# A change to a kernel

A Trainium2 kernel in Tile for eight cores. Each change is traced through the code before it is run; then its result is given, and at the end why.

## The inputs

From the reference program:

~~~python
D_MODEL = 1024
BATCH = 1
SEQ = 512
DEPTH = 2
RW_HEADS = 8
RW_HEAD_DIM = 64
RW_WIDTH = RW_HEADS * RW_HEAD_DIM
RW_DECAY_RANK = 64
RW_ICLR_RANK = 64
RW_GATE_RANK = 160
RW_GN_EPS = 64e-5
RW_PROJ = 3 * RW_WIDTH + RW_DECAY_RANK + RW_ICLR_RANK + RW_GATE_RANK
SC_WIDTH = 512
SC_CONV = 3
SC_PROJ = 3 * SC_WIDTH
AB_PROJ = RW_PROJ + SC_PROJ
AB_OUT_IN = RW_WIDTH + SC_WIDTH
DIL_PATTERNS = ((128, 1), (512, 4), (2048, 16))
N_GROUPS = 3
DIL_HEADS = 8
DIL_HEAD_DIM = 64
DIL_WIDTH = DIL_HEADS * DIL_HEAD_DIM
DIL_PROJ = N_GROUPS * 3 * DIL_WIDTH
BLOCK = 128
N_BUCKETS = 32
MAX_DISTANCE = 2048
D_FF = 4 * D_MODEL
N_EVEN = (DEPTH + 1) // 2
N_ODD = DEPTH // 2
DEEPNORM_ALPHA = (2 * DEPTH) ** 0.25
DEEPNORM_BETA = (8 * DEPTH) ** -0.25
LN_EPS = 1e-5
kernel_name = 'hybrid_rwkv7_shortconv_dilated_attn_trunk'
_drawn_inputs = setup_float32
def setup_float32(seed: int = 0) -> dict:
    key = jax.random.key(0)
    ks = iter(jax.random.split(key, 32))
    D = D_MODEL
    def nrm(shape, s):
        return s * jax.random.normal(next(ks), shape, jnp.float32)
    return {
        'x': nrm((BATCH, SEQ, D), 1.0),
        'c': nrm((BATCH, D), 1.0),
        'ada_w': nrm((DEPTH, D, 6 * D), 0.1 * D ** -0.5),
        'ada_b': nrm((DEPTH, 6 * D), 0.01),
        'ln_g': 1.0 + nrm((DEPTH, 2, D), 0.02),
        'ln_b': nrm((DEPTH, 2, D), 0.02),
        'ab_w_in': nrm((N_EVEN, D, AB_PROJ), D ** -0.5),
        'rw_mu': jax.random.uniform(next(ks), (N_EVEN, RW_PROJ), jnp.float32),
        'rw_w0': -2.0 + nrm((N_EVEN, RW_WIDTH), 1.0),
        'rw_w_up': nrm((N_EVEN, RW_DECAY_RANK, RW_WIDTH), RW_DECAY_RANK ** -0.5),
        'rw_a0': nrm((N_EVEN, RW_WIDTH), 0.5),
        'rw_a_up': nrm((N_EVEN, RW_ICLR_RANK, RW_WIDTH), RW_ICLR_RANK ** -0.5),
        'rw_g_up': nrm((N_EVEN, RW_GATE_RANK, RW_WIDTH), RW_GATE_RANK ** -0.5),
        'rw_k_k': 0.85 + nrm((N_EVEN, RW_WIDTH), 0.05),
        'rw_k_a': 1.0 + nrm((N_EVEN, RW_WIDTH), 0.05),
        'rw_r_k': nrm((N_EVEN, RW_HEADS, RW_HEAD_DIM), 0.1),
        'rw_lnx_g': 1.0 + nrm((N_EVEN, RW_WIDTH), 0.02),
        'rw_lnx_b': nrm((N_EVEN, RW_WIDTH), 0.02),
        'sc_conv_w': nrm((N_EVEN, SC_CONV, SC_WIDTH), SC_CONV ** -0.5),
        'ab_w_out': nrm((N_EVEN, AB_OUT_IN, D), DEEPNORM_BETA * AB_OUT_IN ** -0.5),
        'dil_w_qkv': nrm((N_ODD, D, DIL_PROJ), D ** -0.5),
        'dil_w_out': nrm((N_ODD, DIL_WIDTH, D), DEEPNORM_BETA * DIL_WIDTH ** -0.5),
        'rel_bias': nrm((N_BUCKETS, N_GROUPS * DIL_HEADS), 0.5),
        'mlp_w1': nrm((DEPTH, D, D_FF), D ** -0.5),
        'mlp_w2': nrm((DEPTH, D_FF, D), DEEPNORM_BETA * D_FF ** -0.5),
    }
def setup_float32(seed=0):
    import zlib
    import numpy as np
    out = dict(_drawn_inputs(seed))
    spreads = {}
    factors = {'ada_b': 4.023,
     'rw_w_up': 4.352,
     'rw_k_k': 123.112,
     'rw_k_a': 6.986,
     'rw_lnx_g': 77.726,
     'rw_lnx_b': 79.554}
    for name, (base, spread) in spreads.items():
        noise = np.random.default_rng([zlib.crc32(name.encode()), seed]).standard_normal(out[name].shape)
        drawn = base * np.exp(spread * noise) if base else spread * noise
        out[name] = jnp.asarray(drawn.astype(out[name].dtype))
    for name, factor in factors.items():
        out[name] = (out[name] * factor).astype(out[name].dtype)
    return out
def setup_inputs():
    return {k: jnp.asarray(v).astype(jnp.bfloat16) for k, v in setup_float32(0).items()}
~~~

## The kernel

This version passes the check below. Parts that the changes do not touch are left out, as marked.

~~~python
import math
from contextlib import ExitStack
import numpy as np
import ml_dtypes
import concourse.bass as bass
from concourse import mybir
from concourse.kernels.custom_comms.mesh import tile_mesh_allgather_device, tile_mesh_alltoall_device
F32 = mybir.dt.float32
BF = mybir.dt.bfloat16
U16 = mybir.dt.uint16
ALU = mybir.AluOpType
ACT = mybir.ActivationFunctionType
AX = mybir.AxisListType
GROUPS = [list(range(8))]
W8 = ("core_a", "core_b", "hbm")
ALPHA = 4.0 ** 0.25
LN_EPS = 1e-5
GN_EPS = 64e-5
NEG = -1.0e30
CDEC = math.exp(-0.5) / 2.0
SPANS = ((128, 1), (128, 4), (128, 16))
def input_shard_spec():
# ... lines 23 to 39 left out
def _bucket(dist):
    exact = 16
    d = np.maximum(dist, 1).astype(np.float32)
    logd = np.log(d / np.float32(exact)) / np.float32(math.log(2048 / exact))
    large = np.minimum(exact + (logd * np.float32(exact)).astype(np.int32), 31)
    return np.where(dist < exact, dist, large)
# ... lines 46 to 65 left out
def kernel(tc, ins, outs):
    nc = tc.nc
    PE, V, S, G, SY = nc.tensor, nc.vector, nc.scalar, nc.gpsimd, nc.sync
# ... lines 69 to 82 left out
    hv = nc.dram_tensor("hvec", [3, 512], BF, kind="Internal")
    with ExitStack() as stack:
        sb = stack.enter_context(tc.sbuf_pool(name="sb", bufs=1))
        psp = stack.enter_context(tc.psum_pool(name="psp", bufs=8))
        phase = ExitStack()
        pool = [phase.enter_context(tc.sbuf_pool(name="rw", bufs=1))]
        def T(shape, dt, name, tag=None, bufs=None):
            return pool[0].tile(shape, dt, name=name, tag=tag or name, bufs=bufs)
        def P(shape, dt, name):
            return sb.tile(shape, dt, name=name)
        def PS(name, dt=F32):
            return psp.tile([128, 512 if dt == F32 else 1024], dt, name=name, tag="ps")
        def mm(out, lhsT, rhs, start=True, stop=True):
            return PE.matmul(out, lhsT, rhs, start=start, stop=stop, skip_group_check=True)
        flip = [0]
        def ev(out, in_):
            flip[0] ^= 1
            if flip[0]:
                S.copy(out, in_)
            else:
                V.tensor_copy(out, in_)
        ENG = mybir.EngineType
        sched = tc.manual_schedule(engines={ENG.PE, ENG.Activation, ENG.DVE, ENG.SP})
        sched.__enter__()
        win = ins["ab_w_in"][0].rearrange("(k p) n -> p k n", p=128)
        rmu = ins["rw_mu"]
        ccol = T([128, 1], BF, "ccol")
        SY.dma_start(out=ccol[:], in_=ins["c"][0].rearrange("(p a) -> p a", a=1))
        cb = P([128, 448], BF, "cb")
        S.dma_start(out=cb[:, 0:128], in_=c_bf[:, 0:128])
        ident, anti = cb[:, 0:128], cb[:, 128:256]
        bdones, bdC = cb[:, 256:384], cb[:, 384:448]
        ada1 = T([128, 2048], BF, "ada1")
        SY.dma_start(out=ada1[:], in_=ins["ada_w"][0, :, 0:2048])
        adab_r = T([96, 128], BF, "adab_r")
        SY.dma_start(out=adab_r[:], in_=ins["ada_b"][:, :].flatten().rearrange("(a p) -> a p", p=128))
        xn = T([128, 4, 1024], BF, "xn")
        for a in range(4):
            SY.dma_start(out=xn[:, a, :], in_=ins["x"][0, a * 128:(a + 1) * 128, :])
        S.preload_act_table_set("exp_and_others")
        vrow = T([16, 128], BF, "vrow")
        G.memset(vrow[:], 0.0)
        def dup(row, src):
            return (
                row.rearrange("a (b p) -> a b p", b=2),
                src.unsqueeze(1).to_broadcast([1, 2, 64]),
            )
        G.dma_start(out=vrow[3:5, :], in_=rmu[0, 1536:1792].rearrange("(a p) -> a p", p=128))
# ... lines 131 to 155 left out
        csg = T([128, 1], F32, "csg")
        V.tensor_scalar(csg[:], cth[:], 0.5, 0.5, ALU.mult, ALU.add)
        cT = P([128, 1], BF, "cT")
        V.tensor_mul(cT[:], csg[:], ccol[:])
        def gemv(w, n, p, o_):
            for m in range(n):
                mm(p[:, o_ + m:o_ + m + 1], w[:, m * 128:(m + 1) * 128], cT[:])
# ... lines 163 to 168 left out
        def behind(dma, inst):
            tc.add_manual_dep(
                dma.ins, inst.ins.name,
                mybir.DependencyInfo(mybir.DependencyClass.Sync, mybir.DependencyReason.DATA),
                reason="bulk loads follow the exchange",
            )
# ... lines 175 to 224 left out
        for a in range(4):
            if a == 1:
                PE.transpose(p[:, 0:96], adab_r[:], ident[0:96, 0:96])
            for k in range(8):
                PE.transpose(
                    pxt[k // 2][:, k % 2 * 512 + a * 128:k % 2 * 512 + (a + 1) * 128],
                    xn[:, a, k * 128:(k + 1) * 128],
                    ident,
                )
        pvr = PS("p_vr", BF)
        PE.transpose(pvr[:, 0:16], vrow[:], ident[0:16, 0:16])
        adab = P([128, 96], F32, "adab")
        V.tensor_copy(adab[:], p[:, 0:96])
# ... lines 238 to 242 left out
        KS = (0, 5, 1, 6, 2, 3, 7, 4)
        uT = T([128, 8, 512], BF, "uT")
        for k in KS:
# ... lines 246 to 248 left out
            else:
                V.tensor_scalar(uT[:, k, :], px, mod0[:, 8 + k:9 + k], mod0[:, k:k + 1], ALU.mult, ALU.add)
        vec = T([128, 24], F32, "vec")
        V.tensor_copy(vec[:, 0:16], pvr[:, 0:16])
        omu = T([128, 6], F32, "omu")
        V.tensor_scalar(omu[:], vec[:, 0:6], -1.0, 1.0, ALU.mult, ALU.add)
        hvc = T([128, 5], F32, "hvc")
        V.tensor_scalar_mul(hvc[:, 0:2], vec[:, 6:8], 0.5)
        V.tensor_scalar_mul(hvc[:, 2:3], vec[:, 9:10], 0.5)
        V.tensor_scalar(hvc[:, 3:4], vec[:, 9:10], -0.5, 1.0, ALU.mult, ALU.add)
        V.tensor_scalar_mul(hvc[:, 4:5], vec[:, 8:9], -1.0)
        def pmm(lhs, n, name):
            p = PS("p_" + name)
            for k in KS:
                mm(p[0:n, :], lhs(k), uT[:, k, :], k == 0, k == 4)
            return p
        def mixa(p, n, idx, name):
            o = T([128, 512], BF, "mix_" + name)
            S.activation(o[0:n, :], p[0:n, :], ACT.Identity, scale=omu[0:n, idx:idx + 1])
            return o
        def mixb(o, p, n, idx):
            V.scalar_tensor_tensor(
                o[0:n, 1:512], p[0:n, 0:511], vec[0:n, idx:idx + 1], o[0:n, 1:512], ALU.mult, ALU.add
            )
        def mixs(o, p, idx, name):
            s_ = T([128, 256], BF, "spl_" + name)
            V.tensor_copy(s_[0:64, 0:1], o[0:64, 0:1])
            V.scalar_tensor_tensor(
                s_[0:64, 1:256], p[0:64, 0:255], vec[0:64, idx:idx + 1], o[0:64, 1:256], ALU.mult, ALU.add
            )
            V.scalar_tensor_tensor(
                s_[64:128, :], p[0:64, 255:511], vec[0:64, idx:idx + 1], o[0:64, 256:512], ALU.mult, ALU.add
            )
            return s_
        HV = ((0, 64), (64, 128))
        def split_mm(p, lhsT, rhs):
            for h, (lo, hi) in enumerate(HV):
                mm(p[lo:hi, 0:256], lhsT, rhs[:, h * 256:(h + 1) * 256])
        def c2(ap):
            return ap.rearrange("p (c t) -> p c t", c=2)
        fillers = []
        def fill(n=None):
            for _ in range(len(fillers) if n is None else min(n, len(fillers))):
                fillers.pop(0)()
# ... lines 293 to 302 left out
        thz = T([128, 256], F32, "thz")
        mkb = mixa(p_kb, 128, 1, "kb")
        S.activation(thz[:], pz[:, 0:256], ACT.Tanh, bias=hvc[:, 0:1], scale=0.5)
        tha = T([128, 256], BF, "tha")
        S.activation(tha[:], pa_[:, 0:256], ACT.Tanh, bias=hvc[:, 1:2], scale=0.5)
        S.preload_act_table_set("natural_log_exp_and_others")
        p_rh = pmm(lambda k: wA[:, k, 0, :], 128, "rh")
        kS = mixs(mkb, p_kb, 1, "k")
        kkr = T([128, 256], BF, "kkr")
        V.tensor_scalar_mul(kkr[:], kS[:], hvc[:, 4:5])
        ksq = T([128, 256], BF, "ksq")
        V.tensor_mul(ksq[:], kkr[:], kkr[:])
        V.tensor_tensor_scan(Lx[:, 1:257], thz[:], onesf[:], 0.0, ALU.add, ALU.add)
        pss = PS("p_ss")
        mm(pss[:, 0:256], bdones, ksq[:])
        p_vc = pmm(lambda k: wA[:, k, 2, :], 128, "vc")
        pv2 = PS("p_v2", BF)
        PE.transpose(pv2[:, 0:8], vrow2[:], ident[0:8, 0:8])
        Lc = T([128, 2, 129], F32, "Lc")
        l0 = Lx[:, :]
# ... lines 323 to 325 left out
        lss = T([128, 256], F32, "lss")
        S.activation(lss[:], pss[:, 0:256], ACT.Ln, bias=epsc[:, 3:4])
        rn = T([128, 256], F32, "rn")
        S.activation(rn[:], lss[:], ACT.Exp, scale=-0.5)
        E = T([128, 2, 129], BF, "E")
        S.activation(E[:], Lc[:], ACT.Exp, scale=-CDEC)
        Ei = T([128, 2, 128], BF, "Ei")
        S.activation(Ei[:], Lc[:, :, 1:129], ACT.Exp, scale=CDEC)
        nic = T([128, 256], BF, "nic")
        V.tensor_scalar(nic[:], tha[:], -0.5, -0.5, ALU.mult, ALU.add)
        nkk = T([128, 256], BF, "nkk")
        V.scalar_tensor_tensor(nkk[:], rn[:], 1e12, kkr[:], ALU.min, ALU.mult)
        AR = T([128, 2, 2, 128], BF, "AR")
        bb = T([128, 256], BF, "bb")
        V.tensor_mul(bb[:], nic[:], nkk[:])
        V.tensor_mul(AR[:, :, 0, :], c2(nkk[:]), E[:, :, 0:128])
        Bt = T([128, 256], BF, "Bt")
        V.tensor_mul(c2(Bt[:]), c2(bb[:]), Ei[:])
        mrh = mixa(p_rh, 128, 0, "rh")
        mvc = mixa(p_vc, 128, 2, "vc")
        rvc = T([64, 520], BF, "raw_vc")
        G.memset(rvc[:, 0:1], 0.0)
        S.copy(rvc[:, 1:513], p_vc[0:64, :])
        kmod = T([128, 256], BF, "kmod")
        G.tensor_scalar(kmod[:], tha[:], hvc[:, 2:3], hvc[:, 3:4], ALU.mult, ALU.add)
        kh = T([128, 256], BF, "kh")
        G.tensor_mul(kh[:], kmod[:], kS[:])
        Kt = T([128, 256], BF, "Kt")
        G.tensor_mul(c2(Kt[:]), c2(kh[:]), Ei[:])
        bdCm = T([64, 64], BF, "bdCm")
        G.tensor_scalar_mul(bdCm[:], bdC[0:64, :], vec[0:64, 2:3])
        p_gx = PS("p_gx")
        def gx(k, q):
            o_, n_ = (1, 128) if q == 0 else (0, 129)
            t0_ = q * 128 + o_ - 1
            mm(
                p_gx[q * 32:(q + 1) * 32, o_:129], w_lr[:, k, 256:288], uT[:, k, t0_:t0_ + n_],
                k == 0, k == 4,
            )
        def Z(name, w=256):
            t = T([128, w], BF, name)
            G.memset(t[:], 0.0)
            return t[:].rearrange("p (c t) -> p c t", c=2)
        Nd = [Z(f"Nd{h}") for h in range(2)]
        NdT = [Z(f"NdT{h}") for h in range(2)]
        No, AakT = [None, None], [None, None]
        def below(h, src, name, pat, base, mult):
            raw = T([128, 2, 128], BF, f"{name}_raw{h}")
            S.copy(raw[:], src)
            o = T([128, 2, 128], BF, f"{name}{h}")
            sh = [128, 2] + [n for _, n in pat[1:]]
            v = lambda t: t[:].rearrange("p c (a b) -> p c a b", b=16) if len(pat) == 3 else t[:]
            G.affine_select(v(o), v(raw), pat, ALU.is_ge, 0.0, base=base, channel_multiplier=mult)
            return o
        def causal(h, src):
            raw = T([128, 4, 128], BF, f"Ar_raw{h}")
            S.copy(raw[:], src)
            o = T([128, 2, 2, 128], BF, f"ArT{h}")
            G.affine_select(o[:].rearrange("p c a t -> p (c a) t"), raw[:], [[0, 4], [1, 128]], ALU.is_ge, 0.0, base=0, channel_multiplier=-1)
            return o[:, :, 0, :], o[:, :, 1, :]
        def mb(j):
            return mk[:, j, :].unsqueeze(1).to_broadcast([128, 2, 128])
        def hp(t, h):
            return t[HV[h][0]:HV[h][1]]
        def sigm(o, ge, m_, n):
            return [
                lambda: S.activation(ge, m_, ACT.Exp, scale=-1.0),
                lambda: S.activation(ge, ge, ACT.Ln, bias=epsc[0:n, 2:3]),
                lambda: S.activation(o, ge, ACT.Exp, scale=-1.0),
            ]
        def prod(name, h, lhs, rhs, add=None, eng=None):
            p = PS("p_" + name)
            o = T([128, 2, 128], BF, f"{name}{h}")
            for c in range(2):
                d = p[:, c * 128:(c + 1) * 128]
                mm(d, lhs[:, c, :], rhs[:, c, :], True, add is None)
                if add is not None:
                    mm(d, ident, add[:, c, :], False, True)
            (V.tensor_copy if eng else S.copy)(o[:], p[:, 0:256].rearrange("p (c t) -> p c t", c=2))
            return o
        R2 = (0, 1)
        N2, N2T, N4, N4T, D2T, N8, D3T, DT = ([None, None] for _ in range(8))
        Q, QT, X0, Q2, Q2T, X1, Q4T, X2, X3 = ([None, None] for _ in range(9))
        gs0 = T([128, 512], BF, "gs0")
        gs1 = T([128, 128], BF, "gs1")
        ge0 = T([128, 512], F32, "ge0")
        ge1 = T([128, 128], F32, "ge1")
        pbs = [PS("p_gb") for _ in R2]
        pns = [PS("p_n") for _ in R2]
        for h in R2:
            A_, B_ = hp(AR, h), hp(Bt, h)
            for c in range(2):
                mm(pns[h][:, c * 128:(c + 1) * 128], A_[:, c, 0, :], B_[:, c * 128:(c + 1) * 128])
            for c in range(2):
                mm(pbs[h][:, c * 128:(c + 1) * 128], B_[:, c * 128:(c + 1) * 128], A_[:, c, 0, :])
        pbv = [p[:, 0:256].rearrange("p (c t) -> p c t", c=2) for p in pbs]
        pnv = [p[:, 0:256].rearrange("p (c t) -> p c t", c=2) for p in pns]
        V.tensor_copy(vec[:, 16:24], pv2[:, 0:8])
        for h in R2:
            V.copy_predicated(Nd[h], mb(0), pnv[h])
            V.copy_predicated(NdT[h], mb(2), pbv[h])
        tok = [T([128, 2, 3, 64], BF, f"tok{h}") for h in R2]
        RHS = [T([128, 2, 128], BF, f"RHS{h}") for h in R2]
        def tokens(h, eng):
            p = PS("p_tok", BF)
            for c in range(2):
                cs = slice(c * 128, (c + 1) * 128)
                for j, src in enumerate((hp(AR, h)[:, c, 0, :], hp(Bt, h)[:, cs], hp(Kt, h)[:, cs])):
                    PE.transpose(p[:, (c * 3 + j) * 64:(c * 3 + j + 1) * 64], src, ident[HV[h][0]:HV[h][1], HV[h][0]:HV[h][1]])
            v = p[:, 0:384].rearrange("p (c j d) -> p c j d", c=2, j=3)
            eng(tok[h][:, :, 1:3, :], v[:, :, 1:3, :])
            eng(RHS[h][:, :, 0:64], v[:, :, 0, :])
        pvt = PS("p_vt")
        def values(h):
            for c in range(2):
                t_ = h * 256 + c * 128
                d = pvt[:, (2 * h + c) * 64:(2 * h + c + 1) * 64]
                mm(d, mvc[0:64, t_:t_ + 128], bdC[0:64, :], True, False)
                mm(d, rvc[0:64, t_:t_ + 128], bdCm[:], False, True)
        def gram_k(h):
            p = PS("p_gk")
            A_, K_ = hp(AR, h), hp(Kt, h)
            for c in range(2):
                mm(p[:, c * 128:(c + 1) * 128], K_[:, c * 128:(c + 1) * 128], A_[:, c, 0, :])
            return p[:, 0:256].rearrange("p (c t) -> p c t", c=2)
        def off_block(h):
            No[h] = below(h, pnv[h], "No", [[0, 2], [-16, 8], [0, 16]], -16, 1)
        def d2t(h):
            p = PS("p_D2T")
            for c in range(2):
                d = p[:, c * 128:(c + 1) * 128]
                mm(d, N2[h][:, c, :], NdT[h][:, c, :], True, False)
                mm(d, N2[h][:, c, :], ident, False, False)
                mm(d, ident, NdT[h][:, c, :], False, False)
                mm(d, ident, ident, False, True)
            D2T[h] = T([128, 2, 128], BF, f"D2T{h}")
            S.copy(D2T[h][:], p[:, 0:256].rearrange("p (c t) -> p c t", c=2))
        mm(p_gx[0:32, 0:1], zrow[:, 0:32], zrow[:, 0:1], True, True)
        p_g0 = PS("p_g0")
        p_m2 = PS("p_m2")
        def cond(w_, n, o_):
            for m in range(n):
                fillers.append(lambda m=m: mm(p_m2[:, o_ + m:o_ + m + 1], w_[:, m * 128:(m + 1) * 128], cT[:]))
        for k in KS:
            fillers.append(lambda k=k: mm(p_g0[:], w_lr[:, k, 128:256], uT[:, k, :], k == 0, k == 4))
        cond(ada2, 32, 0)
        for k in KS:
            for q in range(4):
                fillers.append(lambda k=k, q=q: gx(k, q))
        cond(ada3, 48, 32)
        fill(3)
        N2[0] = prod("N2", 0, NdT[0], Nd[0])
        N2T[0] = prod("N2T", 0, Nd[0], NdT[0], eng=1)
        off_block(0)
        N2[1] = prod("N2", 1, NdT[1], Nd[1])
        N2T[1] = prod("N2T", 1, Nd[1], NdT[1], eng=1)
        values(0)
        values(1)
        for h in R2:
            N4[h] = prod("N4", h, N2T[h], N2[h])
            N4T[h] = prod("N4T", h, N2[h], N2T[h], eng=1)
        off_block(1)
        tokens(0, V.tensor_copy)
        fill(1)
        d2t(0)
        N8[0] = prod("N8", 0, N4T[0], N4[0], eng=1)
        d2t(1)
        N8[1] = prod("N8", 1, N4T[1], N4[1], eng=1)
        pkv = [gram_k(0), gram_k(1)]
        for h in R2:
            AakT[h] = below(h, pkv[h], "AakT", [[0, 2], [1, 128]], -1, -1)
        for h in R2:
            V.tensor_copy(tok[h][:, :, 0, :], pvt[:, h * 128:(h + 1) * 128].rearrange("p (c d) -> p c d", c=2))
        for h in R2:
            D3T[h] = prod("D3T", h, N4[h], D2T[h], D2T[h])
        tokens(1, V.tensor_copy)
        fill(1)
        for h in R2:
            DT[h] = prod("DT", h, N8[h], D3T[h], D3T[h], eng=h)
        pav = PS("p_av")
        for h in R2:
            for c in range(2):
                mm(pav[:, (2 * h + c) * 64:(2 * h + c + 1) * 64], AakT[h][:, c, :], tok[h][:, c, 0, :])
        for h in R2:
            V.tensor_copy(RHS[h][:, :, 64:128], pav[:, h * 128:(h + 1) * 128].rearrange("p (c v) -> p c v", c=2))
        fill(3)
        for h in R2:
            QT[h] = prod("QT", h, No[h], DT[h], eng=1)
            Q[h] = prod("Q", h, DT[h], No[h])
        for h in R2:
            X0[h] = prod("X0", h, DT[h], RHS[h], eng=h)
        rS = mixs(mrh, p_rh, 0, "r")
        V.tensor_mul(AR[:, :, 1, :], c2(rS[:]), E[:, :, 1:129])
        fill(10)
        for h in R2:
            Q2T[h] = prod("Q2T", h, Q[h], QT[h], eng=1)
            Q2[h] = prod("Q2", h, QT[h], Q[h])
        for h in R2:
            X1[h] = prod("X1", h, QT[h], X0[h], X0[h], eng=h)
        pq2 = [PS("p_gq") for _ in R2]
        for h in R2:
            A_, B_, K_ = hp(AR, h), hp(Bt, h), hp(Kt, h)
            for c in range(2):
                for a, t in enumerate((B_, K_)):
                    mm(pq2[h][:, (2 * c + a) * 128:(2 * c + a + 1) * 128], t[:, c * 128:(c + 1) * 128], A_[:, c, 1, :])
        ArT = [causal(h, pq2[h][:].rearrange("p (a t) -> p a t", a=4)) for h in R2]
        ArbT, ArkT = [a for a, _ in ArT], [a for _, a in ArT]
        hh_, b_, c_ = mrh[64:128, :], mkb[64:128, :], mvc[64:128, :]
        cvf = T([128, 4, 512], F32, "cvf")
        zc, t0, t1 = cvf[64:128, 0, :], cvf[64:128, 1, :], cvf[64:128, 2, :]
        ycat = T([128, 8, 64], BF, "ycat")
        G.tensor_mul(zc, c_, hh_)
        G.tensor_scalar_mul(t0, zc, vec[64:128, 21:22])
        G.tensor_scalar_mul(t1[:, 1:512], zc[:, 0:511], vec[64:128, 20:21])
        G.tensor_add(t0[:, 1:512], t0[:, 1:512], t1[:, 1:512])
        G.tensor_scalar_mul(t1[:, 2:512], zc[:, 0:510], vec[64:128, 19:20])
        G.tensor_add(t0[:, 2:512], t0[:, 2:512], t1[:, 2:512])
        G.tensor_mul(ycat[64:128].rearrange("p s t -> p (s t)"), t0, b_)
        fill(10)
        mg0 = mixa(p_g0, 128, 4, "g0")
        lsh = T([64, 2], F32, "lsh")
        gd = T([64, 3], F32, "gdelta")
        gc = T([64, 3], F32, "gc")
        V.tensor_copy(lsh[:, 0:1], Lx[64:128, 64:65])
        V.tensor_copy(lsh[:, 1:2], Lx[64:128, 192:193])
        V.tensor_sub(gd[:, 0:1], Lx[0:64, 192:193], Lx[0:64, 64:65])
        V.scalar_tensor_tensor(gd[:, 1:2], Lx[0:64, 256:257], Lx[0:64, 192:193], lsh[:, 0:1], ALU.subtract, ALU.add)
        V.tensor_sub(gd[:, 2:3], lsh[:, 1:2], lsh[:, 0:1])
        S.activation(gc[:], gd[:], ACT.Exp, scale=-CDEC)
        p_ln = PS("p_ln", BF)
        PE.transpose(p_ln[:, 0:64], lnr[:], ident[0:64, 0:64])
        lnc = P([128, 64], F32, "lnc")
        V.tensor_copy(lnc[:], p_ln[:, 0:64])
        for a_ in (16, 32, 40, 56, 64, 80, 88):
            G.tensor_scalar_add(adab[:, a_:a_ + 8], adab[:, a_:a_ + 8], 1.0)
        aff = []
        for n_ in range(4):
            t = P([128, 4, 8], F32, f"aff_{n_}")
            g_, b_ = lnc[:, n_ * 8:n_ * 8 + 8], lnc[:, 32 + n_ * 8:40 + n_ * 8]
            G.tensor_scalar_mul(t[:, 2, :], g_, ALPHA)
            G.tensor_scalar_mul(t[:, 3, :], b_, ALPHA)
            if n_ == 3:
                G.tensor_copy(t[:, 0, :], g_)
                G.tensor_copy(t[:, 1, :], b_)
            aff.append(t)
        for h in R2:
            Q4T[h] = prod("Q4T", h, Q2[h], Q2T[h], eng=1)
        for h in R2:
            X2[h] = prod("X2", h, Q2T[h], X1[h], X1[h], eng=h)
        mixb(mg0, p_g0, 128, 4)
        pm = PS("p_m")
        ph = PS("p_h")
        py = PS("p_y")
        mm(ph[0:64, 0:256], zrow[:, 0:64], zrow[:, 0:256], True, False)
        for c in range(4):
            h, cc = divmod(c, 2)
            mm(ph[0:64, c * 64:(c + 1) * 64], tok[h][:, cc, 2, :], tok[h][:, cc, 0, :], False, False)
        fill(12)
        sg0 = sigm(gs0[:], ge0[:], mg0[:], 128)
        for h in R2:
            X3[h] = prod("X3", h, Q4T[h], X2[h], X2[h], eng=h)
        sg0[0]()
        fill(len(fillers) - 48)
        ms2 = P([128, 80], F32, "ms2")
        gate2 = V.tensor_copy(ms2[:, 0:32], p_m2[:, 0:32])
        mg2 = P([128, 8, 32], F32, "mg2")
        tile_mesh_allgather_device(tc, mg2[:], ms2[:, 0:32], "R p f -> S p R f", replica_groups=GROUPS)
        rk = T([128, 256], BF, "rk")
        V.scalar_tensor_tensor(rk[:], rS[:], vec[:, 16:17], kh[:], ALU.mult, ALU.mult)
        mgx = T([128, 128], BF, "mix_gx")
        S.activation(mgx[:], p_gx[:, 1:129], ACT.Identity, scale=omu[:, 5:6])
        V.scalar_tensor_tensor(mgx[:], p_gx[:, 0:128], vec[:, 5:6], mgx[:], ALU.mult, ALU.add)
        vS = T([128, 256], BF, "spl_v")
        sg1 = sigm(gs1[:], ge1[:], mgx[:], 128)
# ... lines 600 to 607 left out
        def load_mlp(l, alloc, g_):
            w1[l] = alloc([128, 8, 512], BF, f"w1_{l}")
            d = SY.dma_start(out=w1[l][:], in_=ins["mlp_w1"][l].rearrange("(k p) n -> p k n", p=128))
            behind(d, g_)
            w2[l] = alloc([128, 4, 1024], BF, f"w2_{l}")
            d = SY.dma_start(out=w2[l][:], in_=ins["mlp_w2"][l].rearrange("(k p) n -> p k n", p=128))
            behind(d, g_)
        load_mlp(0, P, gate2)
        Zs = T([64, 4, 64], BF, "Zs")
        MT = T([64, 4, 64], BF, "MT")
        QyT = T([64, 2, 256], BF, "QyT")
        pq = [PS("p_q") for _ in R2]
        def xw(c):
            return X3[c // 2][:, c % 2, 0:64]
        def xu(c):
            return X3[c // 2][:, c % 2, 64:128]
        def state(c):
            mm(ph[0:64, c * 64:(c + 1) * 64], tok[c // 2][:, c % 2, 1, :], xu(c), False, c == 0)
        def trans(c):
            m_ = pm[0:64, c * 64:(c + 1) * 64]
            mm(m_, xw(c), tok[c // 2][:, c % 2, 1, :], True, False)
            mm(m_, ident[0:64, 0:64], ident[0:64, 0:64], False, True)
        def query(c):
            h, cc = divmod(c, 2)
            q_ = pq[h][0:64, cc * 128:(cc + 1) * 128]
            mm(q_, xw(c), ArbT[h][:, cc, :], True, False)
            mm(q_, ident[HV[h][0]:HV[h][1], HV[h][0]:HV[h][1]], hp(AR, h)[:, cc, 1, :], False, True)
        def yout(c, lhs, rhs, stop):
            h, cc = divmod(c, 2)
            mm(py[HV[h][0]:HV[h][1], cc * 128:(cc + 1) * 128], lhs, rhs, False, stop)
        def carry(c):
            mm(ph[0:64, c * 64:(c + 1) * 64], MT[:, c, :], Zs[:, c, :], False, True)
            V.tensor_scalar_mul(Zs[:, c + 1, :], ph[0:64, c * 64:(c + 1) * 64], gc[:, c:c + 1])
        def gmm(h):
            lo, hi = HV[h]
            hs = slice(h * 256, (h + 1) * 256)
            mm(pg[lo:hi, 256:512], gup[:, 0, :], gs0[:, hs], True, False)
            for q in range(2):
                mm(pg[lo:hi, 256 + q * 128:384 + q * 128], gup[:, 1 + 2 * h + q, :], gs1[:], False, True)
        def mod_in(mod_, mg, n_, a_):
            V.reduce_sum(mod_, mg[:].rearrange("p r f -> p f r"), AX.X)
            V.tensor_add(mod_, mod_, adab[:, a_:a_ + n_])
        abk = [P([128, 8, 2], BF, f"abk{n_}") for n_ in range(3)]
        def affine(n_, mod_, sc, sh):
            t = aff[n_]
            g_, b_ = lnc[:, n_ * 8:n_ * 8 + 8], lnc[:, 32 + n_ * 8:40 + n_ * 8]
            V.tensor_mul(t[:, 0, :], g_, mod_[:, sc * 8:sc * 8 + 8])
            V.tensor_mul(t[:, 1, :], b_, mod_[:, sc * 8:sc * 8 + 8])
            V.tensor_add(t[:, 1, :], t[:, 1, :], mod_[:, sh * 8:sh * 8 + 8])
            V.tensor_scalar_mul(abk[n_][:, :, 0], t[:, 0, :], -1.0)
            V.tensor_copy(abk[n_][:, :, 1], t[:, 1, :])
# ... lines 659 to 685 left out
        for h in range(2):
            V.scalar_tensor_tensor(
                vS[HV[h][0]:HV[h][1], :], rvc[:, h * 256:(h + 1) * 256], vec[0:64, 2:3], mvc[0:64, h * 256:(h + 1) * 256], ALU.mult, ALU.add
            )
        V.tensor_mul(bon[:], pbo[:, 0:256], vS[:])
# ... lines 691 to 701 left out
        def shift_rows(n_, wide, blk_w, out_by=S.copy, mid=None):
# ... lines 703 to 716 left out
            for m in range(nb):
                n = 64 if m == 4 else 128
                PE.transpose(p[:, m * 128:m * 128 + n], cc[0:n, m, :], ident[0:n, 0:n])
            if out_by is None:
                return out_, p[:, 0:out_.shape[-1]]
            out_by(out_[:], p[:, 0:out_.shape[-1]])
            return out_
        fill()
        p = PS("p_xo", BF)
        for k in range(8):
            PE.transpose(p[:, k * 64:(k + 1) * 64], xo[:, k * 128:(k + 1) * 128], ident[0:64, 0:64])
        xa = P([128, 8, 64], BF, "xa0")
        p_xo = p
# ... lines 730 to 735 left out
        gy = T([128, 256], F32, "gy")
        V.scalar_tensor_tensor(gy[:], py[:, 0:256], vec[:, 17:18], gate[:], ALU.mult, ALU.mult)
        gbon = T([128, 256], F32, "gbon")
        V.scalar_tensor_tensor(gbon[:], bon[:], vec[:, 18:19], gate[:], ALU.add, ALU.mult)
        V.tensor_mul(gy[:], gy[:], gvr[:])
        for h, (lo, hi) in enumerate(HV):
            V.tensor_add(
                ycat[0:64, 4 * h:4 * h + 4, :].rearrange("p s t -> p (s t)"), gy[lo:hi, :], gbon[lo:hi, :]
            )
        V.tensor_copy(ms2[:, 32:80], p_m2[:, 32:80])
# ... lines 746 to 748 left out
        H = P([128, 4, 128], BF, "Hank")
# ... lines 750 to 757 left out
        for j, (g, o_) in enumerate(((0, 0), (0, 128), (1, 0), (2, 0))):
            SY.dma_start(out=H[:, j, :], in_=bass.AP(hva.tensor, hva.offset + g * 512 + o_, [(1, 128), (1, 128)]))
        sched.__exit__(None, None, None)
        yR = P([128, 8, 64], BF, "yR")
        tile_mesh_alltoall_device(tc, yR[:], ycat[:], replica_groups=GROUPS)
        mg3 = P([128, 8, 48], F32, "mg3")
        tile_mesh_allgather_device(tc, mg3[:], ms2[:, 32:80], "R p f -> S p R f", replica_groups=GROUPS)
# ... lines 765 to 768 left out
        dwo = T([64, 8, 1024], BF, "dwo")
        sched = tc.manual_schedule(engines={ENG.PE, ENG.Activation, ENG.DVE})
        sched.__enter__()
        def warm(n):
            p = PS("p_warm")
            for _ in range(n):
                mm(p[:], onesD[:], zmov[:])
        def stat(st, rsq, k):
            mm(st[:, 0:128], onesD[:], rsq[:, k].rearrange("p a t -> p (a t)"), k == 0, k == 7)
        def own_norm(rsq, ms, rs, idx):
            d = T([128, 8, 64], BF, f"ln_d{idx}", "ln_d")
            V.tensor_sub(d[:], rsq[:, :, 0, :], ms[:].unsqueeze(1).to_broadcast([128, 8, 64]))
            z = T([128, 8, 64], BF, f"ln_z{idx}", "ln_z")
            return d, z
        def affine_to(o, z, af, j, ks):
            for k in ks:
                if k % 2:
                    S.activation(o[:, k, :], z[:, k, :], ACT.Identity, bias=af[:, j + 1, k:k + 1], scale=af[:, j, k:k + 1])
                else:
                    V.tensor_scalar(o[:, k, :], z[:, k, :], af[:, j, k:k + 1], af[:, j + 1, k:k + 1], ALU.mult, ALU.add)
        def moments(st, epsv, idx):
            msq = T([128, 64], F32, f"ln_q{idx}", "ln_q")
# ... lines 791 to 793 left out
            if epsv is None:
                V.tensor_scalar(vr[:], vr[:], 0.0, LN_EPS, ALU.max, ALU.add)
            else:
                V.scalar_tensor_tensor(vr[:], vr[:], 0.0, epsv[:], ALU.max, ALU.add)
            lv = T([128, 64], F32, f"ln_l{idx}", "ln_l")
            S.activation(lv[:], vr[:], ACT.Ln)
# ... lines 800 to 802 left out
        def exchange(n, shared):
            cm = tc.collective(replica_groups=GROUPS, shared_outs=shared, sems=n)
            cc = cm.__enter__()
            incs = {}
            def send(q, o_, i_, kind, pat):
                incs[q] = cc.remote_dma_broadcast_einops(o_, i_, remote_sem=cc.sems[q], **{kind: pat})
            def wait(q):
                cc.wait_inc(cc.sems[q], incs[q], acquire=[shared[q]])
            return send, wait, lambda: cm.__exit__(None, None, None)
        class Next:
            def __init__(self, idx, base, scaled):
                self.idx, self.base, self.scaled = idx, base, scaled
                self.gs = [T([128, 8, 2, 64], BF, f"ug{idx}_{q}", f"ug{q}", 2) for q in range(4)]
                self.svg = T([128, 8, 64], BF, f"svg{idx}", "svg", 2)
                self.shared = [g_[:] for g_ in self.gs] + [self.svg[:]]
                if scaled:
                    self.fg = T([128, 8, 64], BF, f"fgt{idx}", "fgt")
                    self.shared.append(self.fg[:])
                self.ra = T([128, 8, 64], BF, f"ra{idx}", "ra", 2)
                self.sv = T([128, 64], BF, f"sv{idx}", "sv", 2)
            def link(self, send, wait, done):
                self.send, self.wait, self.done, self.seen = send, wait, done, set()
            def piece(self, q, src):
                a_ = aff[self.idx][:, 0, 2 * q:2 * q + 2].unsqueeze(2).to_broadcast([128, 2, 64])
                V.tensor_mul(self.ra[:, 2 * q:2 * q + 2], src, a_)
                self.send(self.base + q, self.gs[q][:], self.ra[:, 2 * q:2 * q + 2], "repeat", "R p f t -> S p R f t")
            def ug(self, k):
                if k // 2 not in self.seen:
                    self.seen.add(k // 2)
                    self.wait(self.base + k // 2)
                return self.gs[k // 2][:, :, k % 2, :]
            def close(self, st, rsq, epsv, mid=None):
                idx, b_ = self.idx, self.base
                ms, vr, lv = moments(st, epsv, idx)
                V.tensor_copy(self.sv[0:64, :], ms[0:64, :])
                S.activation(self.sv[64:128, :], lv[64:128, :], ACT.Exp, scale=0.5)
                self.send(b_ + 4, self.svg[:], self.sv[:], "repeat", "R p f -> S p R f")
                rs = T([128, 64], BF, f"ln_r{idx}", "ln_r", 2)
                S.activation(rs[:], lv[:], ACT.Exp, scale=-0.5)
                if self.scaled:
                    self.send(b_ + 5, self.fg[:], rs[:], "repeat", "R p f -> S p R f")
                    self.wait(b_ + 5)
                self.wait(b_ + 4)
                if mid:
                    mid()
# ... lines 848 to 881 left out
            def tail():
                stat(st, rsq, 6)
                stat(st, rsq, 7)
                return nx.close(st, rsq, None)
# ... lines 886 to 890 left out
        def mlp(nx, tail, l, mod, idx, corr, beside=None, after=None):
            ug = nx.ug
            hps = [PS("p_h1") for _ in range(4)]
            def fc1(m, k):
                return mm(hps[m][:].rearrange("p (r t) -> p r t", r=8), w1[l][:, k, m * 128:(m + 1) * 128], ug(k), k == 0, False)
            hT = T([128, 4, 512], BF, f"hT{idx}", "hT")
            hr = T([128, 4, 512], BF, f"hr{idx}", "hr")
            def piece(q, ms_):
                for m in ms_:
                    for k in (2 * q, 2 * q + 1):
                        g_ = fc1(m, k)
                return g_
# ... lines 903 to 920 left out
            PIECES = ((0, 1), (2, 3), (4, 5), (6,), (7,))
# ... lines 922 to 932 left out
            def fc2(n, ks):
                if n not in pys:
                    pys[n] = PS("p_y2")
                for k in ks:
                    mm(pys[n][:], w2[l][:, k, n * 128:(n + 1) * 128], hT[:, k, :], k == 0, k == 3)
            def evac(n):
                q, j = (n // 2, n % 2) if n < 6 else (n - 3, 0)
                o, i_ = yss[q][:, :, j, :], pys[n][:].rearrange("p (s t) -> p s t", s=8)
                sc = mod[:, 40 + n:41 + n]
                if n % 2:
                    S.activation(o, i_, ACT.Copy, scale=sc)
                else:
                    V.tensor_scalar_mul(o, i_, sc)
                if n == PIECES[q][-1]:
                    send(q, yrs[q][:], yss[q][:], "rearrange", "R p S f t -> S p R f t")
# ... lines 948 to 969 left out
            def stat2(q):
                if after:
                    for k in (2 * q, 2 * q + 1):
                        stat(st, rsq, k)
                    return
                for k in (2 * q, 2 * q + 1):
                    for a in range(2):
                        mm(stc[0:64, a:a + 1], rsq[:, k, a, :], onesD[:, 0:1], False, k == 7)
# ... lines 978 to 1028 left out
        def load_mod():
            mod_in(mod1[:], mg3, 48, 48)
            affine(1, mod1, 1, 0)
            affine(2, mod1, 4, 3)
        def load_qkv(g_):
            for j in range(9):
                behind(SY.dma_start(out=wq[:, :, j, :], in_=wqv[:, :, bass.ds(pid * 64 + j * 512, 64)]), g_)
            behind(SY.dma_start(out=dwo[:], in_=ins["dil_w_out"][0].rearrange("(r p) n -> p r n", p=64)), g_)
        SL = {"q0": (0, 0), "q1": (0, 1), "k0": (1, 0), "k1": (1, 1), "q2": (2, 0), "v0": (2, 1), "k2": (3, 0), "v1": (3, 1), "v2": (4, 0)}
# ... lines 1038 to 1043 left out
        def proj(nn, j, q):
            if j not in pts:
                pts[j] = PS("p_qkv")
            for k in (2 * q, 2 * q + 1):
                for hf, n in enumerate(names[j]):
                    w_ = wq[:, k, int(n[1]) * 3 + col[n[0]], :]
                    l_ = mm(pts[j][hf * 64:hf * 64 + 64, :].rearrange("p (r t) -> p r t", r=8), w_, nn.ug(k), k == 0, False)
            return l_
        def shift(nn, j):
            for hf, n in enumerate(names[j]):
                i_ = int(n[1]) * 3 + col[n[0]]
                l_ = mm(pts[j][hf * 64:hf * 64 + 64, :], corq[0][:, i_ * 64:(i_ + 1) * 64], nn.svg[:].rearrange("p r t -> p (r t)"), False, True)
            return l_
        def after(step, nn):
            if step == 0:
                proj(nn, 0, 0)
                proj(nn, 1, 0)
            elif step == 1:
                corq[0] = shift_rows(1, 1, lambda k, m: wq[:, k, :, :].rearrange("p a d -> p (a d)")[:, m * 128:min(m * 128 + 128, 576)], out_by=None, mid=lambda: nn.stat())
            else:
                S.copy(corq[0][0][:], corq[0][1])
                corq[0] = corq[0][0]
                for q in (1, 2, 3):
                    for j in (0, 1):
                        proj(nn, j, q)
        nx, xa = mlp(nx, tail, 0, mod0, 1, corr0, (load_mod, load_qkv), after)
        fg = nx.fg[:].rearrange("p r t -> p (r t)")
        def perm(ap, g):
            if g == 0:
                return ap.rearrange("p (b t) -> p b t", b=4)
            if g == 1:
                return ap.rearrange("p (l r) -> p r l", r=4)
            return ap.rearrange("p (l m r) -> p m l r", m=4, r=4)
        def slot(ap, g):
            return ap.rearrange("p (m l r) -> p m l r", m=4, r=4) if g == 2 else ap.rearrange("p (b t) -> p b t", b=4)
        def views(n):
            j, hf = SL[n]
            g = int(n[1])
            ps_ = slice(hf * 64, hf * 64 + 64)
            return slot(qk[n], g), perm(pts[j][ps_, :], g), perm(fg[ps_, :], g)
        def take(n):
            dv, src, f_ = views(n)
            if n == "q2":
                S.mul(dv, src, 0.125)
                V.tensor_mul(dv, dv, f_)
            elif n[0] == "q":
                V.scalar_tensor_tensor(dv, src, 0.125, f_, ALU.mult, ALU.mult)
            else:
                V.tensor_mul(dv, src, f_)
        def blk_(n, b):
            return qk[n][:, b * 128:(b + 1) * 128]
        SETS = (
# ... lines 1096 to 1107 left out
        def score(si):
            g, hk, prs = SETS[si]
            n = len(prs)
            p = PS("p_s")
            mm(p[:, 0:n * 128].rearrange("p (b t) -> p b t", b=n), H[:, hk, :], anti.unsqueeze(1).to_broadcast([128, n, 128]), True, False)
            for j, (qb, kb) in enumerate(prs):
                mm(p[:, j * 128:(j + 1) * 128], blk_(f"q{g}", qb), blk_(f"k{g}", kb), False, j == n - 1)
            V.reduce_max(mx[:, si, 4 - n:4], p[:, 0:n * 128].rearrange("p (b t) -> p b t", b=n), AX.X)
        def row(g):
            si = (0, 2, 3)[g]
            prow[g] = PS("p_row")
            dv = perm(prow[g][0:1, :], g)
            for b in range(4):
                rhs = ident.rearrange("p (l r) -> p l r", r=4) if g == 2 else ident
                mm(dv[:, b], mxb[:, si, b:b + 1], rhs)
        ptt = {}
        def score_t(si):
            g, hk, prs = SETS[si]
            n = len(prs)
            p = PS("p_t")
            ptt[si] = p
            mm(p[:, 0:n * 128].rearrange("p (b t) -> p b t", b=n), anti, H[:, hk, :].unsqueeze(1).to_broadcast([128, n, 128]), True, False)
            for j, (qb, kb) in enumerate(prs):
                mm(p[:, j * 128:(j + 1) * 128], blk_(f"k{g}", kb), blk_(f"q{g}", qb), False, False)
        pt = {}
        def expo(si):
            g, hk, prs = SETS[si]
            n = len(prs)
            p = ptt[si]
            mv = perm(nM[:], g)
            if g == 2:
                mm(p[:, 0:512].rearrange("p (m l r) -> p m l r", m=4, r=4), ones[0:1, :], mv, False, True)
            else:
                mm(p[:, 0:n * 128].rearrange("p (b t) -> p b t", b=n), ones[0:1, :], mv[:, 4 - n:4], False, True)
            pt[si] = T([128, 512], BF, f"pt{si}")
            S.activation(pt[si][:, 0:n * 128], p[:, 0:n * 128], ACT.Exp)
        def tokmaj(gs_):
            p = PS("p_vt", BF)
            for i_, g in enumerate(gs_):
                hf = SL[f"v{g}"][1]
                for b in range(4):
                    PE.transpose(p[:, (i_ * 4 + b) * 64:(i_ * 4 + b + 1) * 64], blk_(f"v{g}", b), ident[hf * 64:hf * 64 + 64, hf * 64:hf * 64 + 64])
            n = 4 * len(gs_)
            o_, i_ = vtk[:, gs_[0] * 4:gs_[0] * 4 + n, 0:64], p[:, 0:n * 64].rearrange("p (a d) -> p a d", d=64)
            V.tensor_mul(o_, i_, ftk[:, gs_[0] * 4:gs_[0] * 4 + n].unsqueeze(2).to_broadcast([128, n, 64]))
        def weigh(si):
            g, hk, prs = SETS[si]
            ov = perm(po[:, :], g)
            for j, (qb, kb) in enumerate(prs):
                pb_ = pt[si][:, j * 128:(j + 1) * 128]
                if g == 2:
                    pb_ = pb_.rearrange("p (l r) -> p l r", r=4)
                mm(ov[:, qb], vtk[:, g * 4 + kb, :], pb_, False, si == 3)
# ... lines 1161 to 1268 left out
~~~

## The check

Each version is built for the chip and then run in the instruction-level simulator with its race detector on. The run must end, and the outputs must be finite and agree with the reference within bounds. A version can fail by a data race, a semaphore race, a deadlock, NaN or inf, wrong values, a read of memory that it has not written, or a refusal by the build. The simulator fills memory that was never written with NaN and refuses most reads of bytes that still belong to an earlier tile. Tile gives a tile its slot at its first write; tiles of one tag take their slots in the order in which the code first writes them, while other ready work may be reordered; a deadlock over slots is found when the kernel is built.

## Change 1, to the kernel above

~~~diff
--- before.py
+++ after.py
@@ -102,7 +102,7 @@
             else:
                 V.tensor_copy(out, in_)
         ENG = mybir.EngineType
-        sched = tc.manual_schedule(engines={ENG.PE, ENG.Activation, ENG.DVE, ENG.SP})
+        sched = tc.manual_schedule(engines={ENG.PE, ENG.Activation, ENG.DVE, ENG.SP, ENG.Pool})
         sched.__enter__()
         win = ins["ab_w_in"][0].rearrange("(k p) n -> p k n", p=128)
         rmu = ins["rw_mu"]
@@ -341,11 +341,18 @@
         V.tensor_mul(AR[:, :, 0, :], c2(nkk[:]), E[:, :, 0:128])
         Bt = T([128, 256], BF, "Bt")
         V.tensor_mul(c2(Bt[:]), c2(bb[:]), Ei[:])
+        V.tensor_copy(vec[:, 16:24], pv2[:, 0:8])
         mrh = mixa(p_rh, 128, 0, "rh")
         mvc = mixa(p_vc, 128, 2, "vc")
         rvc = T([64, 520], BF, "raw_vc")
         G.memset(rvc[:, 0:1], 0.0)
         S.copy(rvc[:, 1:513], p_vc[0:64, :])
+        def Z(name, w=256):
+            t = T([128, w], BF, name)
+            G.memset(t[:], 0.0)
+            return t[:].rearrange("p (c t) -> p c t", c=2)
+        Nd = [Z(f"Nd{h}") for h in range(2)]
+        NdT = [Z(f"NdT{h}") for h in range(2)]
         kmod = T([128, 256], BF, "kmod")
         G.tensor_scalar(kmod[:], tha[:], hvc[:, 2:3], hvc[:, 3:4], ALU.mult, ALU.add)
         kh = T([128, 256], BF, "kh")
@@ -354,6 +361,13 @@
         G.tensor_mul(c2(Kt[:]), c2(kh[:]), Ei[:])
         bdCm = T([64, 64], BF, "bdCm")
         G.tensor_scalar_mul(bdCm[:], bdC[0:64, :], vec[0:64, 2:3])
+        hh_, b_, c_ = mrh[64:128, :], mkb[64:128, :], mvc[64:128, :]
+        cvf = T([128, 4, 512], F32, "cvf")
+        zc, t0, t1 = cvf[64:128, 0, :], cvf[64:128, 1, :], cvf[64:128, 2, :]
+        ycat = T([128, 8, 64], BF, "ycat")
+        G.tensor_mul(zc, c_, hh_)
+        G.tensor_scalar_mul(t0, zc, vec[64:128, 21:22])
+        G.tensor_scalar_mul(t1[:, 1:512], zc[:, 0:511], vec[64:128, 20:21])
         p_gx = PS("p_gx")
         def gx(k, q):
             o_, n_ = (1, 128) if q == 0 else (0, 129)
@@ -362,12 +376,6 @@
                 p_gx[q * 32:(q + 1) * 32, o_:129], w_lr[:, k, 256:288], uT[:, k, t0_:t0_ + n_],
                 k == 0, k == 4,
             )
-        def Z(name, w=256):
-            t = T([128, w], BF, name)
-            G.memset(t[:], 0.0)
-            return t[:].rearrange("p (c t) -> p c t", c=2)
-        Nd = [Z(f"Nd{h}") for h in range(2)]
-        NdT = [Z(f"NdT{h}") for h in range(2)]
         No, AakT = [None, None], [None, None]
         def below(h, src, name, pat, base, mult):
             raw = T([128, 2, 128], BF, f"{name}_raw{h}")
@@ -420,7 +428,6 @@
                 mm(pbs[h][:, c * 128:(c + 1) * 128], B_[:, c * 128:(c + 1) * 128], A_[:, c, 0, :])
         pbv = [p[:, 0:256].rearrange("p (c t) -> p c t", c=2) for p in pbs]
         pnv = [p[:, 0:256].rearrange("p (c t) -> p c t", c=2) for p in pns]
-        V.tensor_copy(vec[:, 16:24], pv2[:, 0:8])
         for h in R2:
             V.copy_predicated(Nd[h], mb(0), pnv[h])
             V.copy_predicated(NdT[h], mb(2), pbv[h])
@@ -479,27 +486,32 @@
         off_block(0)
         N2[1] = prod("N2", 1, NdT[1], Nd[1])
         N2T[1] = prod("N2T", 1, Nd[1], NdT[1], eng=1)
-        values(0)
-        values(1)
         for h in R2:
             N4[h] = prod("N4", h, N2T[h], N2[h])
             N4T[h] = prod("N4T", h, N2[h], N2T[h], eng=1)
+            values(h)
         off_block(1)
-        tokens(0, V.tensor_copy)
-        fill(1)
+        pkv = [gram_k(0), gram_k(1)]
+        rS = T([128, 256], BF, "spl_r")
+        V.tensor_copy(rS[0:64, 0:1], mrh[0:64, 0:1])
+        V.scalar_tensor_tensor(rS[0:64, 1:256], p_rh[0:64, 0:255], vec[0:64, 0:1], mrh[0:64, 1:256], ALU.mult, ALU.add)
+        def keys(h):
+            AakT[h] = below(h, pkv[h], "AakT", [[0, 2], [1, 128]], -1, -1)
+        keys(0)
         d2t(0)
         N8[0] = prod("N8", 0, N4T[0], N4[0], eng=1)
+        keys(1)
         d2t(1)
         N8[1] = prod("N8", 1, N4T[1], N4[1], eng=1)
-        pkv = [gram_k(0), gram_k(1)]
-        for h in R2:
-            AakT[h] = below(h, pkv[h], "AakT", [[0, 2], [1, 128]], -1, -1)
+        tokens(0, V.tensor_copy)
+        G.tensor_add(t0[:, 1:512], t0[:, 1:512], t1[:, 1:512])
+        G.tensor_scalar_mul(t1[:, 2:512], zc[:, 0:510], vec[64:128, 19:20])
+        V.scalar_tensor_tensor(rS[64:128, :], p_rh[0:64, 255:511], vec[0:64, 0:1], mrh[0:64, 256:512], ALU.mult, ALU.add)
+        for h in R2:
+            D3T[h] = prod("D3T", h, N4[h], D2T[h], D2T[h])
         for h in R2:
             V.tensor_copy(tok[h][:, :, 0, :], pvt[:, h * 128:(h + 1) * 128].rearrange("p (c d) -> p c d", c=2))
-        for h in R2:
-            D3T[h] = prod("D3T", h, N4[h], D2T[h], D2T[h])
         tokens(1, V.tensor_copy)
-        fill(1)
         for h in R2:
             DT[h] = prod("DT", h, N8[h], D3T[h], D3T[h], eng=h)
         pav = PS("p_av")
@@ -508,15 +520,14 @@
                 mm(pav[:, (2 * h + c) * 64:(2 * h + c + 1) * 64], AakT[h][:, c, :], tok[h][:, c, 0, :])
         for h in R2:
             V.tensor_copy(RHS[h][:, :, 64:128], pav[:, h * 128:(h + 1) * 128].rearrange("p (c v) -> p c v", c=2))
-        fill(3)
+        fill(2)
         for h in R2:
             QT[h] = prod("QT", h, No[h], DT[h], eng=1)
             Q[h] = prod("Q", h, DT[h], No[h])
         for h in R2:
             X0[h] = prod("X0", h, DT[h], RHS[h], eng=h)
-        rS = mixs(mrh, p_rh, 0, "r")
         V.tensor_mul(AR[:, :, 1, :], c2(rS[:]), E[:, :, 1:129])
-        fill(10)
+        fill(2)
         for h in R2:
             Q2T[h] = prod("Q2T", h, Q[h], QT[h], eng=1)
             Q2[h] = prod("Q2", h, QT[h], Q[h])
@@ -530,18 +541,9 @@
                     mm(pq2[h][:, (2 * c + a) * 128:(2 * c + a + 1) * 128], t[:, c * 128:(c + 1) * 128], A_[:, c, 1, :])
         ArT = [causal(h, pq2[h][:].rearrange("p (a t) -> p a t", a=4)) for h in R2]
         ArbT, ArkT = [a for a, _ in ArT], [a for _, a in ArT]
-        hh_, b_, c_ = mrh[64:128, :], mkb[64:128, :], mvc[64:128, :]
-        cvf = T([128, 4, 512], F32, "cvf")
-        zc, t0, t1 = cvf[64:128, 0, :], cvf[64:128, 1, :], cvf[64:128, 2, :]
-        ycat = T([128, 8, 64], BF, "ycat")
-        G.tensor_mul(zc, c_, hh_)
-        G.tensor_scalar_mul(t0, zc, vec[64:128, 21:22])
-        G.tensor_scalar_mul(t1[:, 1:512], zc[:, 0:511], vec[64:128, 20:21])
-        G.tensor_add(t0[:, 1:512], t0[:, 1:512], t1[:, 1:512])
-        G.tensor_scalar_mul(t1[:, 2:512], zc[:, 0:510], vec[64:128, 19:20])
         G.tensor_add(t0[:, 2:512], t0[:, 2:512], t1[:, 2:512])
         G.tensor_mul(ycat[64:128].rearrange("p s t -> p (s t)"), t0, b_)
-        fill(10)
+        fill(11)
         mg0 = mixa(p_g0, 128, 4, "g0")
         lsh = T([64, 2], F32, "lsh")
         gd = T([64, 3], F32, "gdelta")
~~~

### Trace

1. Hunks in order.
- `manual_schedule` gains `ENG.Pool`.
- `V.tensor_copy(vec[:, 16:24], pv2[:, 0:8])` moves up, before `mrh`.
- The `Z` memsets (`Nd`, `NdT`) move before `kmod`.
- `cvf`, `ycat` and the first three conv instructions move up behind `bdCm`.
- The old `Z` block and the old `vec` copy disappear.
- `values(h)` moves into the N4 loop. `gram_k` comes before `d2t`. `rS` is written out as three V instructions, split around `keys`, `d2t` and `N8`. `tokens(0)` moves behind N8, and the `tok[..0..]` copies move behind D3T. Two conv instructions move up. Two `fill(1)` go.
- `fill(3)`, `fill(10)`, `fill(10)` become 2, 2, 11, and the `mixs(mrh, ...)` call goes.
- Only the last two conv instructions stay in place.

2. Question: does any moved Pool read precede its writer? `G.tensor_scalar_mul(t0, zc, vec[64:128, 21:22])` needs `vec` columns 16 to 23. Their writer now stands before `mrh`, hence before this line. Its own source `pv2` is written by `PE.transpose(pv2[:, 0:8], vrow2[:], ...)`, which is traced much earlier, before `Lc`. `t1` reads column 20 and the later line column 19, both from the same copy. Written under that name before the read, so this closes.

3. `zc` needs `c_ = mvc[64:128]` and `hh_ = mrh[64:128]`. Both come from `mixa(..., 128, ...)`, which writes all 128 partitions and 512 columns and is traced above. `b_ = mkb[64:128]` is older still. `mixs` only reads `o[0:64]`, so the upper halves are unchanged between the old place and the new.

4. Question: is a Python name rebound over the longer distance? `b_` is reassigned by `g_, b_ = lnc[...]` in the `aff` loop, but `G.tensor_mul(ycat..., t0, b_)` still stands before that loop. `gx` uses `t0_` and `o_`, which are local. The other loops use `A_, B_, K_`, `t` and `d`. `t0`, `t1`, `zc` survive. Closed.

5. Conv order on Pool: `t0 = zc*w21`, `t1[1:512] = zc[0:511]*w20`, then `t0 += t1`, then `t1[2:512] = zc[0:510]*w19`, then `t0[2:512] += t1`, then `ycat`. The arithmetic order is the old one. The rewrite of `t1` follows its reader in the trace, so the write-after-read is a tracked dependence. The Trainium skill's GPSIMD page warns that consecutive Pool instructions do not synchronise the cores; here every operand stays on partitions 64 to 127, so each core reads what it wrote itself, and Tile supplies the semaphores too. All operands are SBUF, which Pool may access.

6. `rS` by hand: column 0 for partitions 0:64, then `1:256` from `p_rh[0:64, 0:255]`, then partitions 64:128 from `p_rh[0:64, 255:511]` and `mrh[0:64, 256:512]`. With idx 0 these equal the three statements of `mixs`. Name `spl_r` and shape are the same. All three precede `V.tensor_mul(AR[:, :, 1, :], c2(rS[:]), ...)`, and that precedes `pq2`. No unwritten part is read.

7. Filler counts. `fillers` holds 8 (p_g0) + 32 (ada2) + 8*4 = 32 (gx) + 48 (ada3) = 120. New pops before `mg0`: 3 + 2 + 2 = 7, then `fill(11)` makes 18. The eighth p_g0 matmul, k = 4, is the first of those 11, so `mg0 = mixa(p_g0...)` reads the finished sum. `fill(12)` gives 30, and `fill(len(fillers) - 48)` pops 90 - 48 = 42, reaching 72. So all of ada2 and gx precede `gate2` and `mgx`. The previous 28 + 12 + 32 also came to 72. The last 48 run in the later `fill()`.

8. Accumulation bits. `values(h)` is True then False on one column range before the next range opens, so a new start in the bank clears only bits of finished groups. N4 products of the other head use other tiles. p_g0 and p_m2 are separate banks. No half-open sum is cleared.

9. PSUM slots: is the limit of 8 exceeded at any point of the trace order? At the grams: `p_rh`, two `pns`, two `pbs` = 5. `p_gx` and `p_g0` make 7. `N2[0]` needs another; the `copy_predicated` lines are traced already and release the `pbs`, so it fits. After `off_block(0)` and N4[0]: `p_rh, p_gx, p_g0, pns[1], pvt` = 5, plus the N4[1] and N4T[1] tiles = 7. After `off_block(1)`: 4, and both `gram_k` tiles make 6. `d2t(0)` and `N8[0]` make 8 at most, and `keys(0)` is traced before `d2t(0)`, so `pkv[0]` is released by an S copy that waits only for the grams. `d2t(1)` has `pkv[1]`'s copy traced ahead as well.

10. Next: `tokens(0)` is evacuated by V ahead of the second `rS` part, which releases `p_rh`. `pvt` remains until the `tok` copies behind D3T: `p_gx, p_g0, pvt`, token tile, `p_rh`, two D3T tiles = 7. The PE fits there without waiting on a later instruction. At `pq2`: `p_gx, p_g0`, two X1 tiles and two `pq2` = 6. `p_m2` now first appears in `fill(11)`, which lowers the pressure. No slot cycle shows.

11. Moved PE reads: `gram_k` needs `Kt`, a Pool product. On Pool the order is rvc memset, four Z memsets, kmod, kh, Kt, bdCm, conv, then the selects. None waits for something that depends on a later Pool instruction: `kmod` needs `tha`, `Kt` needs `Ei`, `bdCm` needs `vec` column 2. `No` selects wait for S copies of `pnv`, which depend on `AR` and `Bt` and, through the `copy_predicated` lines traced before them, on the `Nd` memsets, earlier on Pool.

12. `copy_predicated` into `Nd`/`NdT` still follows their memsets. `pav` reads `tok[h][:, c, 0, :]`, copied before it, and `AakT`, produced by `keys`. `X0` reads `RHS`, both halves written. `D3T` needs only N4 and D2T, so its move ahead of the `tok` copies loses no value.

13. Question: can a fixed Pool order hang around `tile_mesh_allgather_device(tc, mg2[:], ...)`, traced inside the schedule? Its send source `ms2[:, 0:32]` is written by `gate2` before it, and every core traces the same order, so each core reaches its own send before any later Pool work. The helper's instructions and lines 163-224 are left out; nothing printed puts a wait before its send. The alltoall stands after `sched.__exit__`.

14. Space: `cvf`, `ycat`, `spl_r`, `Nd` and `NdT` keep name, shape and pool at one slot each, so there is no growth.

15. Weighing: no fault follows from the printed lines. The riskiest new access is Pool's early read of `vec[64:128, 21:22]`, closed by the moved `V.tensor_copy(vec[:, 16:24], pv2[:, 0:8])`. The residual risk is the in-order Pool queue around the hidden collective code. The forecast is that it passes.

Verdict before the run: it passes the check (chance of passing: 80 in 100).

### Result

The version passed the check.

## Why change 1 passed

A near version read memory that it had not written, or went out of bounds:

~~~text
concourse.bass_interp.WorkerFailure: Worker process crashed during simulation: 1 (exit code 1), 2 (exit code 1), 3 (exit code 1), 4 (exit code 1), 5 (exit code 1), 6 (exit code 1), 7 (exit code 1), 8 (exit code 1)
Worker 1 raised RuntimeError: Attempt to read data for sbuf tensor vec_284 (id: 40) accessed memory that's uninitialized
(The other workers' errors are in this exception's `raised`, and on stderr.)
~~~

From that version to this one:

~~~diff
--- before.py
+++ after.py
@@ -342,4 +342,5 @@
         Bt = T([128, 256], BF, "Bt")
         V.tensor_mul(c2(Bt[:]), c2(bb[:]), Ei[:])
+        V.tensor_copy(vec[:, 16:24], pv2[:, 0:8])
         mrh = mixa(p_rh, 128, 0, "rh")
         mvc = mixa(p_vc, 128, 2, "vc")
@@ -428,5 +429,4 @@
         pbv = [p[:, 0:256].rearrange("p (c t) -> p c t", c=2) for p in pbs]
         pnv = [p[:, 0:256].rearrange("p (c t) -> p c t", c=2) for p in pns]
-        V.tensor_copy(vec[:, 16:24], pv2[:, 0:8])
         for h in R2:
             V.copy_predicated(Nd[h], mb(0), pnv[h])
~~~

The place most easily broken is Pool's moved conv. `G.tensor_scalar_mul(t0, zc, vec[64:128, 21:22])` and the line after it, which reads `vec[64:128, 20:21]`, now stand before `p_gx = PS("p_gx")`. `vec` is filled in two parts: `V.tensor_copy(vec[:, 0:16], pvr[:, 0:16])` early, and columns 16 to 23 only by `V.tensor_copy(vec[:, 16:24], pv2[:, 0:8])`. This version traces that second copy before `mrh = mixa(...)`, so both reads follow it and Tile orders them behind it. Its source is ready too: `PE.transpose(pv2[:, 0:8], ...)` is traced before `Lc`.

The near version differs only in leaving that copy after `pnv`, behind both reads in the code. A read traced before its only writer gets no dependence on it. The run stopped with an uninitialized read of `vec_284`. The message names the tile, not the instruction or column; likely it is the column 21 read, the first of these two on Pool, since every printed `vec` read traced before that copy, apart from these two, lies in columns 0 to 15.

In the passing kernel before the change, the whole conv stood after `ArT`, behind the copy. The deciding rule comes from the code and the message: dependences follow trace order, so the writer must come first. Hardware was not run.

The trace in hindsight. The forecast was right. Step 2 decided it: it asked whether a moved Pool read precedes its writer and closed it with the moved copy, the very line whose absence failed the near version.

Step 2 is false in "needs `vec` columns 16 to 23": that line reads only column 21, and the conv as a whole reads 21, 20 and 19. Step 11 is false in "conv, then the selects": three of the seven conv instructions precede the selects of `off_block` and `keys`, two follow these, and two follow `causal`. Step 13 is false in "lines 163-224 are left out": the markers leave out 163 to 168 and 175 to 224, and `behind` stands printed between them.

The filler counts hold: 120 in all, 72 popped before `gate2`, old and new. Step 13 rested on left-out lines; the result settles its doubt about a hang, and steps 9 and 10 on slots, for this build and simulation.

To carry over. When instructions are moved earlier, check for each column slice they read that the line writing that slice, here the second partial fill of `vec`, is moved ahead of them as well; an earlier write to other columns of the same tile does not cover it.
